# A change to a kernel

A Trainium2 kernel in raw Bass. Each change is traced through the code before it is run; then its result is given, and at the end why.

## The inputs

From the reference program:

~~~python
D_MODEL = 2048
BATCH = 1
SEQ = 512
DEPTH = 1
HEAD_DIM = 64
N_MIX_HEADS = D_MODEL // HEAD_DIM
MIX_WIDTH = N_MIX_HEADS * HEAD_DIM
A_HEADS = N_MIX_HEADS // 4
A_KV_HEADS = 2
A_WINDOW = 128
A_BLOCK = 128
B_HEADS = N_MIX_HEADS // 4
MOBA_BLOCK = 256
MOBA_TOPK = 3
MOBA_Q_CHUNK = 32
C_HEADS = N_MIX_HEADS - A_HEADS - B_HEADS
C_PATTERNS = ((128, 1), (512, 4), (2048, 16))
MEM_LEN = 256
X_HEADS = 4
X_HEAD_DIM = 128
X_WIDTH = X_HEADS * X_HEAD_DIM
D_FF = -(-8 * D_MODEL // (3 * 256)) * 256
EPS = 1e-5
SPLIT_WIDTHS = (A_HEADS * HEAD_DIM, A_KV_HEADS * HEAD_DIM, A_KV_HEADS * HEAD_DIM,
                B_HEADS * HEAD_DIM, B_HEADS * HEAD_DIM, B_HEADS * HEAD_DIM,
                C_HEADS * HEAD_DIM, C_HEADS * HEAD_DIM, C_HEADS * HEAD_DIM)
IN_WIDTH = sum(SPLIT_WIDTHS)
kernel_name = 'hybrid_swa_moba_dilated_trunk'
_drawn_inputs = setup_inputs
def setup_inputs(seed: int = 0) -> dict:
    key = jax.random.key(seed)
    ks = jax.random.split(key, 20)
    f32 = jnp.float32
    def w(k, fan_in, fan_out):
        return jax.random.normal(k, (DEPTH, fan_in, fan_out), f32) * fan_in ** -0.5
    def gain(k, n):
        return 1.0 + 0.02 * jax.random.normal(k, (DEPTH, n), f32)
    return {
        'x': jax.random.normal(ks[0], (BATCH, SEQ, D_MODEL), f32),
        'mem': jax.random.normal(ks[1], (BATCH, MEM_LEN, D_MODEL), f32),
        'norm_mix': gain(ks[2], D_MODEL),
        'w_in': w(ks[3], D_MODEL, IN_WIDTH),
        'sinks': 0.5 * jax.random.normal(ks[4], (DEPTH, A_HEADS), f32),
        'gain_a': gain(ks[5], A_HEADS * HEAD_DIM),
        'gain_b': gain(ks[6], B_HEADS * HEAD_DIM),
        'gain_c': gain(ks[7], C_HEADS * HEAD_DIM),
        'w_out': w(ks[8], MIX_WIDTH, D_MODEL),
        'norm_xattn': gain(ks[9], D_MODEL),
        'norm_mem': gain(ks[10], D_MODEL),
        'wq_x': w(ks[11], D_MODEL, X_WIDTH),
        'wk_x': w(ks[12], D_MODEL, X_WIDTH),
        'wv_x': w(ks[13], D_MODEL, X_WIDTH),
        'wo_x': w(ks[14], X_WIDTH, D_MODEL),
        'norm_ffn': gain(ks[15], D_MODEL),
        'w_gate': w(ks[16], D_MODEL, D_FF),
        'w_up': w(ks[17], D_MODEL, D_FF),
        'w_down': w(ks[18], D_FF, D_MODEL),
        'norm_final': 1.0 + 0.02 * jax.random.normal(ks[19], (D_MODEL,), f32),
    }
def setup_inputs(seed=0):
    import zlib
    import numpy as np
    out = dict(_drawn_inputs(seed))
    spreads = {}
    factors = {'sinks': 4.393,
     'gain_a': 7.423,
     'gain_b': 7.189,
     'gain_c': 5.29,
     'norm_xattn': 8.0,
     'norm_mem': 8.0,
     'norm_ffn': 4.946,
     'norm_final': 2.917}
    for name, (base, spread) in spreads.items():
        noise = np.random.default_rng([zlib.crc32(name.encode()), seed]).standard_normal(out[name].shape)
        drawn = base * np.exp(spread * noise) if base else spread * noise
        out[name] = __import__('jax').numpy.asarray(drawn.astype(out[name].dtype))
    for name, factor in factors.items():
        out[name] = (out[name] * factor).astype(out[name].dtype)
    return out
~~~

## The kernel

This version passes the check below. Parts that the changes do not touch are left out, as marked.

~~~python
from contextlib import ExitStack
import concourse.bass as bass
from concourse import mybir
F32 = mybir.dt.float32
F32R = mybir.dt.float32r
ACT = mybir.ActivationFunctionType
ALU = mybir.AluOpType
AX_X = mybir.AxisListType.X
P = 128
SEQ = 512
D_MODEL = 2048
KT = D_MODEL // P
TB = SEQ // P
HEAD_DIM = 64
MEM_LEN = 256
MB = MEM_LEN // P
X_HEADS = 4
D_FF = 5632
FT = D_FF // P
UT = 8
NJ = 4
# ... lines 22 to 29 left out
MIX_SCALE = HEAD_DIM ** -0.5
X_SCALE = float(P) ** -0.5
Q_V = 0
Q_BC = 6
Q_KA = Q_BC + BC_PAIRS
Q_VA = Q_KA + 1
Q_QA = Q_VA + 1
Q_OUT = Q_QA + 1
Q_MEM = Q_OUT + KT // 2
Q_XQ = Q_MEM + KT // NJ
Q_XO = Q_XQ + X_HEADS // 2
Q_FFN = Q_XO + 2
N_QUADS = Q_FFN + FT + 2 * NCH
G_MIX, G_OUT, G_X, G_MEM, G_FFN, G_FIN = (KT * n for n in range(6))
N_GAINS = 6 * KT
S_X, S_B, S_C, S_A, S_H1, S_MEM, S_H2, S_FIN = range(1, 9)
R_X, R_XCOL, R_B, R_C, R_A, R_H1, R_MEM, R_MEMCOL, R_H2, R_FIN = range(1, 11)
# ... lines 47 to 53 stand in the diff
        self.rows, self.cols, self.banks = rows, cols, banks
        self.widths = [0] * banks
        for _, _, w, c, _ in rows:
            self.widths[c // SEQ] = max(self.widths[c // SEQ], c % SEQ + w)
WINDOWED = Layout(
    rows=[(1, 0, 256, 0, 256), (2, 128, 256, 256, 256), (3, 256, 256, 512, 256), (0, 0, 128, 768, 384)],
    cols={0: (0, 0, 2), 1: (256, 1, 2), 2: (512, 2, 2), 3: (768, 3, 1)}, banks=2)
CAUSAL = Layout(
    rows=[(3, 0, 512, 0, 0), (2, 0, 384, 512, 128), (0, 0, 128, 896, 384), (1, 0, 256, 1024, 256)],
    cols={0: (0, 0, 4), 1: (512, 1, 3), 3: (896, 3, 1), 2: (1024, 2, 2)}, banks=3)
E_COLS = 1280
def build(nc, xT, memT, stream, gains, sinks, bias_table, identity, outT):
    with ExitStack() as ctx:
        def sb(stack, name, shape, dt=F32):
            return stack.enter_context(nc.sbuf_tensor(name, shape, dt))
        def sem(name):
            return ctx.enter_context(nc.semaphore(name))
        w_raw = sb(ctx, "w_raw", [P, NJ, UT * P])
        w_hi = sb(ctx, "w_hi", [P, NJ, UT * P], F32R)
        w_lo = sb(ctx, "w_lo", [P, NJ, UT * P], F32R)
# ... lines 74 to 79 left out
        proj_raw = sb(ctx, "proj_raw", [P, SEQ])
# ... lines 81 to 86 left out
        root_col = small[:, 1:5]
        rstd_col = small[:, 5:9]
# ... lines 89 to 108 left out
        with ExitStack() as later:
            h = sb(later, "h", [P, KT, SEQ])
            with ExitStack() as crossing:
                km_hi = sb(crossing, "km_hi", [P, X_HEADS, MEM_LEN], F32R)
                km_lo = sb(crossing, "km_lo", [P, X_HEADS, MEM_LEN], F32R)
                vm_hi = sb(crossing, "vm_hi", [P, MB, X_HEADS * P], F32R)
                vm_lo = sb(crossing, "vm_lo", [P, MB, X_HEADS * P], F32R)
                with ExitStack() as loading:
                    mem_raw = sb(loading, "mem_raw", [P, KT, MEM_LEN])
                    mem_hi = sb(loading, "mem_hi", [P, 4, MEM_LEN], F32R)
                    mem_lo = sb(loading, "mem_lo", [P, 4, MEM_LEN], F32R)
                    mem_rstd = sb(loading, "mem_rstd", [P, MEM_LEN])
                with ExitStack() as heads:
                    x_probs = sb(heads, "x_probs", [P, TB, MEM_LEN])
                    xpT_hi = sb(heads, "xpT_hi", [P, MB, SEQ], F32R)
                    xpT_lo = sb(heads, "xpT_lo", [P, MB, SEQ], F32R)
                    xq_hi = sb(heads, "xq_hi", [P, SEQ], F32R)
                    xq_lo = sb(heads, "xq_lo", [P, SEQ], F32R)
                    xo_hi = sb(heads, "xo_hi", [P, X_HEADS, SEQ], F32R)
                    xo_lo = sb(heads, "xo_lo", [P, X_HEADS, SEQ], F32R)
# ... lines 129 to 133 left out
        ps = ctx.enter_context(nc.psum_tensor("ps", [P, 8, SEQ], F32))
# ... lines 135 to 169 left out
        xq_raw_done = sem("xq_raw_done")
        xq_hi_done = sem("xq_hi_done")
        xq_lo_done = sem("xq_lo_done")
# ... lines 173 to 190 left out
        km_raw_done = sem("km_raw_done")
        km_hi_done = sem("km_hi_done")
        km_lo_done = sem("km_lo_done")
        vm_hi_done = sem("vm_hi_done")
        vm_lo_done = sem("vm_lo_done")
# ... lines 196 to 257 left out
        def _(pool):
# ... lines 259 to 282 left out
            def add_out_squares(slot, pair):
# ... lines 284 to 286 left out
                nc.gpsimd.tensor_tensor(squares[:, 0, :], one(vo, pair), one(vo, pair), ALU.mult).then_inc(out_squared, 1)
# ... lines 288 to 301 left out
            def scale_outs(done, event, inverse, first, count):
                pool.wait_ge(norm_ready, event)
                for t in range(first, first + count):
                    nc.gpsimd.tensor_tensor(vo[:, t, :], vo[:, t, :], inverse, ALU.mult).then_inc(done, 1)
# ... lines 306 to 318 left out
            add_squares(2 * KT, SLOT_MEM, MEM_LEN)
            clear_sum(SLOT_H2, S_H1, 6)
            add_squares(3 * KT, SLOT_H2, SEQ)
            clear_sum(SLOT_FIN, S_MEM, 7)
            add_squares(4 * KT, SLOT_FIN, SEQ)
            pool.wait_ge(norm_ready, R_FIN)
            for n in range(KT):
                if out_engine[n] == 1:
                    pool.wait_ge(gained, n + 1)
                    nc.gpsimd.tensor_tensor(h[:, n, :], h[:, n, :], rstd[:, :], ALU.mult).then_inc(out_ready[1], 1)
        @block.scalar
        def _(act):
# ... lines 331 to 336 left out
            act.dma_start(proj_raw[:, 0:P], identity).then_inc(tables_landed, 16)
            def split(q, j):
                act.wait_ge(w_landed[j], q * 16 + 16)
                passed(act, w_used[j], q)
                nc.scalar.activation(w_hi[:, j, :], w_raw[:, j, :], ACT.Copy).then_inc(w_hi_done[j], 1)
            def scaled_hi(k, src, column):
                nc.scalar.activation(one(act_hi, k), src, ACT.Copy, scale=gain_col(column, k)).then_inc(act_hi_done, 1)
# ... lines 344 to 350 left out
            def take_root(summed, event, dst, src, n_features, inverted=None):
                act.wait_ge(norm_summed, summed)
                passed(act, norm_ready, event - 1 if inverted is None else inverted)
                nc.scalar.activation(dst, src, ACT.Sqrt, bias=eps, scale=1.0 / n_features).then_inc(norm_root, 1)
            def k_hi(pair):
                for n in range(2):
                    act.wait_ge(proj_raw_done, k_event(pair))
                    nc.scalar.activation(k_twice[rows_of(n), n, :], proj_raw[rows_of(n), :], ACT.Copy)\
                        .then_inc(proj_hi_done[n], 1)
                for n in range(2):
                    last = nc.scalar.activation(k_twice[rows_of(1 - n), n, :], proj_raw[rows_of(n), :], ACT.Copy)
                last.then_inc(k_doubled, 1)
            def q_hi(pair):
                for n in range(2):
                    act.wait_ge(proj_raw_done, q_event(pair))
                    nc.scalar.activation(q_both[rows_of(n), n, :], proj_raw[rows_of(n), :], ACT.Copy)\
# ... lines 367 to 376 left out
            nc.scalar.activation(ident[:, :], proj_raw[:, 0:P], ACT.Copy).then_inc(ident_set, 1)
            for u in range(2 * NJ, NJ * (Q_BC + 1) + 3):
                split(u // NJ, u % NJ)
                if u == 9:
                    take_root(S_X, R_X, root[:, :], ps[:, 4, :], D_MODEL)
                    take_root(S_X, R_XCOL, root_col, ps[:, 5, 0:TB], D_MODEL)
                if u < NJ * Q_BC + NJ and u % 8 == 3:
# ... lines 384 to 386 left out
                    for b in range(TB):
                        slots = vo[:, NJ * group:NJ * (group + 1), b * P:(b + 1) * P]
                        nc.scalar.activation(slots, ps[:, 4 * (group % 2) + b, :].rearrange("p (s n) -> p s n", n=P),
                                             ACT.Copy, scale=rstd_col[:, b:b + 1]).then_inc(v_copied, 1)
# ... lines 391 to 393 left out
            def stage_v(pair):
# ... lines 395 to 400 left out
                for n in range(2):
                    last = nc.scalar.activation(v_both[n][:, :, rows_of(n)], v[:, :, rows_of(n)], ACT.Copy)
                last.then_inc(v_hi_done, 1)
            def stage_va():
# ... lines 405 to 407 left out
                for n in range(2):
                    last = nc.scalar.activation(v_both[n][:, :, rows_of(n)], v[:, :, rows_of(n)], ACT.Copy)
# ... lines 410 to 418 left out
            def normalized_hi(n, pair):
# ... lines 420 to 425 left out
                for i, _, w, c, _ in lay.rows:
                    nc.scalar.activation(probs_hi[:, c:c + w], probs[n][:, c:c + w], ACT.Copy,
                                         scale=row_inv[n][:, i:i + 1]).then_inc(probs_hi_done[n], 1)
            def turned_hi(n, pair, lay=None):
                lay = lay or layout(pair)
                for b in range(lay.banks):
                    act.wait_ge(turned[n][b], pair + 1)
                    w = lay.widths[b]
                    nc.scalar.activation(probsT_hi[:, b * SEQ:b * SEQ + w], ps[:, head_bank(n, b), :w], ACT.Copy)\
                        .then_inc(pT_hi_done[n][b], 1)
            def copy_out(n, pair):
# ... lines 437 to 441 left out
                nc.scalar.activation(dst, ps[rows_of(1 - n), head_bank(n, 2), :], ACT.Copy)\
# ... lines 443 to 469 left out
            def last_cycle(m):
                pair = BC_PAIRS + m
                turned_hi(1, pair - 1)
                for t in {2: range(6), 3: range(C_PAIRS, BC_PAIRS)}.get(m, ()):
                    if t % 8 == 0:
                        act.wait_ge(w_used[2 + t // 8], Q_QA + 1)
                    out_hi(t)
                copy_out(1, pair - 1)
                exponentials(0, pair, True)
                normalized_hi(0, pair)
                if m < 2:
                    split(Q_VA + m, 3)
                if m == 2:
                    for t in range(6, C_PAIRS):
                        out_hi(t)
                exponentials(1, pair, True)
                if m == 0:
                    take_root(S_B, R_B, root[:, :], ps[:, 4, :], B_PAIRS * P)
# ... lines 488 to 501 stand in the diff
                    copy_out(0, pair)
                    q_hi(pair + 1)
                else:
                    if m < 3:
                        q_hi(pair + 1)
                    copy_out(0, pair)
                    if m < 3:
                        split(*late)
            cycle(0)
            with act.Fori(1, BC_PAIRS) as pair:
                cycle(pair)
            for m in range(A_PAIRS):
                last_cycle(m)
            turned_hi(1, PAIRS - 1)
            split(Q_OUT + 1, 1)
            copy_out(1, PAIRS - 1)
# ... lines 518 to 524 left out
            take_root(S_A, R_A, root[:, :], ps[:, 5, :], A_PAIRS * P)
# ... lines 526 to 550 left out
            def mem_part(k):
                if k >= 4:
                    act.wait_ge(w_used[k % NJ], Q_MEM + k // NJ)
                nc.scalar.activation(mem_hi[:, k % 4, :], mem_raw[:, k, :], ACT.Copy,
                                     scale=gain_col(G_MEM, k)).then_inc(mem_hi_done, 1)
            act.wait_ge(mem_landed, 16)
            for k in range(4):
                mem_part(k)
            out_quad(KT // 2 - 1)
            act.wait_ge(w_used[3], Q_MEM)
            for k in range(KT):
                split(Q_MEM + 1 + k // NJ, k % NJ)
                if k + 4 < KT:
                    mem_part(k + 4)
                scaled_hi(k, h[:, k, :], G_X)
                square(2 * KT + k, mem_raw[:, k, :], MEM_LEN)
                if k == 7:
                    take_root(S_H1, R_H1, root[:, :], ps[:, 0, :], D_MODEL)
            def x_query_hi(n):
                act.wait_ge(xq_raw_done, n + 1)
                nc.scalar.activation(xq_hi[:, :], proj_raw[:, :], ACT.Copy).then_inc(xq_hi_done, 1)
            split(Q_XQ + 1, 0)
# ... lines 573 to 587 stand in the diff
                    last = nc.scalar.activation(x_probs[:, i, :], ps[:, 2 + i // 2, (i % 2) * MEM_LEN:(i % 2 + 1) * MEM_LEN],
                                                ACT.Exp, bias=neg_max[0][:, i:i + 1], accum_out=row_sum[0][:, i:i + 1])
                last.then_inc(x_exp, 1)
            def x_turned_hi(n):
                act.wait_ge(x_turned, n + 1)
                for b in range(MB):
                    nc.scalar.activation(xpT_hi[:, b, :], ps[:, 4 + b, :], ACT.Copy).then_inc(xpT_hi_done, 1)
            def x_out_hi(n):
                act.wait_ge(x_mixed, n + 1)
                nc.scalar.activation(xo_hi[:, n, :], ps[:, X_OUT_BANKS[n], :], ACT.Copy).then_inc(xo_hi_done, 1)
            split(Q_XQ + 1, 2)
            split(Q_XQ + 1, 3)
            x_exponentials(0)
            x_query_hi(1)
            for n in range(2):
                split(Q_XO, 2 * n)
# ... lines 604 to 619 stand in the diff
                scaled_hi(n, h[:, n, :], G_FFN)
                square_h(3 * KT + n, n)
                if n % CH == CH - 1:
                    split(Q_FFN, n // CH)
            def gate_up(c, f, q):
                tile = c * CH + f
                split(q + 1, 0)
                split(q + 1, 1)
                act.wait_ge(gate_scaled, tile + 1)
                nc.scalar.activation(gate_val[:, :], gate_val[:, :], ACT.Silu).then_inc(gate_silu, 1)
                split(q + 1, 2)
                split(q + 1, 3)
                own_wait(act, c)
                act.wait_ge(g_raw_done, tile + 1)
                nc.scalar.activation(one(g_hi, (c % 2) * CH + f), up_val[:, :], ACT.Copy).then_inc(g_hi_done, 1)
            for f in range(CH):
                if f == 0:
                    take_root(S_H2, R_H2, root[:, :], ps[:, 0, :], D_MODEL)
# ... lines 638 to 644 left out
            def gain_h(n):
                act.wait_ge(squared, 4 * KT + n + 1)
                nc.scalar.activation(h[:, n, :], h[:, n, :], ACT.Copy, scale=gain_col(G_FIN, n)).then_inc(gained, 1)
# ... lines 648 to 656 left out
            take_root(S_FIN, R_FIN, root[:, :], ps[:, 4, :], D_MODEL)
        @block.vector
        def _(dve):
            def split(q, j):
                dve.wait_ge(w_hi_done[j], q + 1)
                nc.vector.tensor_tensor(w_lo[:, j, :], w_raw[:, j, :], w_hi[:, j, :].bitcast(F32), ALU.subtract)\
                    .then_inc(w_lo_done[j], 1)
            def scaled_lo(event, k, src, column):
                dve.wait_ge(act_hi_done, event)
                nc.vector.scalar_tensor_tensor(act_lo[:, k, :], src, gain[:, column + k:column + k + 1],
                                               act_hi[:, k, :].bitcast(F32), ALU.mult, ALU.subtract)\
                    .then_inc(act_lo_done, 1)
# ... lines 669 to 672 left out
            for u in range(2 * NJ):
                split(u // NJ, u % NJ)
                dve.wait_ge(x_landed[u], 16)
                for k in (2 * u, 2 * u + 1):
                    scaled_lo(k + 1, k, x_raw[:, k, :], G_MIX)
            def stage_v(pair, src=None):
                dve.wait_ge(v_hi_done, pair + 1)
                v = (one(vo, pair) if src is None else src).rearrange("p (b n) -> p b n", n=P)
                for n in range(2):
                    last = nc.vector.tensor_tensor(v_both[n][:, :, rows_of(1 - n)], v[:, :, rows_of(n)],
                                                   v_both[n][:, :, rows_of(n)].bitcast(F32), ALU.subtract)
# ... lines 684 to 691 left out
            def proj_scaled(event, q, j, bank, scale):
# ... lines 693 to 695 left out
                return nc.vector.scalar_tensor_tensor(proj_raw[:, :], ps[:, bank, :], scale, rstd[:, :], ALU.mult, ALU.mult)
            def key(pair, q, bank=1):
                e = k_event(pair)
                proj_scaled(e, q, 1, bank, 1.0).then_inc(proj_raw_done, 1)
                for n in range(2):
                    dve.wait_ge(proj_hi_done[n], e)
                    nc.vector.tensor_tensor(k_lo[rows_of(n), :], proj_raw[rows_of(n), :],
                                            k_twice[rows_of(n), n, :].bitcast(F32), ALU.subtract)\
                        .then_inc(proj_lo_done[n], 1)
            def query(pair, q, j=3, bank=0):
# ... lines 706 to 708 left out
                for n in range(2):
                    dve.wait_ge(proj_hi_done[n], e)
                    nc.vector.tensor_tensor(q_both[rows_of(1 - n), n, :], proj_raw[rows_of(n), :],
                                            q_both[rows_of(n), n, :].bitcast(F32), ALU.subtract)\
                        .then_inc(proj_lo_done[n], 1)
            for u in range(2 * NJ, NJ * (Q_BC + 1) + 3):
                split(u // NJ, u % NJ)
                if u == 9:
                    invert(R_X, rstd[:, :], root[:, :])
                    invert(R_XCOL, rstd_col, root_col)
# ... lines 719 to 722 left out
            def maxima(n, pair, with_sink):
# ... lines 724 to 740 left out
                last = nc.vector.tensor_scalar(neg_max[n], row_max[n], -1.0, None, ALU.mult)
# ... lines 742 to 752 left out
            def normalized_lo(n, pair):
                counts = [in_register(dve, pair * TB + (m + 1)) for m in range(TB)]
                for m, (i, _, w, c, _) in enumerate(layout(pair).rows):
                    own_wait(dve, pair)
                    dve.wait_ge(probs_hi_done[n], counts[m])
                    last = nc.vector.scalar_tensor_tensor(probs_lo[:, c:c + w], probs[n][:, c:c + w], row_inv[n][:, i:i + 1],
                                                          probs_hi[:, c:c + w].bitcast(F32), ALU.mult, ALU.subtract)
                last.then_inc(probs_lo_done[n], 1)
            def turned_lo(n, pair, lay=None):
                lay = lay or layout(pair)
                for b in range(lay.banks):
                    dve.wait_ge(pT_hi_done[n][b], pair + 1)
                    w = lay.widths[b]
                    nc.vector.tensor_tensor(probsT_lo[:, b * SEQ:b * SEQ + w], ps[:, head_bank(n, b), :w],
                                            probsT_hi[:, b * SEQ:b * SEQ + w].bitcast(F32), ALU.subtract)\
                        .then_inc(pT_lo_done[n][b], 1)
            def out_lo(t):
                scaled_lo(KT + t + 1, t, vo[:, OUT_ORDER[t], :], G_OUT)
# ... lines 771 to 791 left out
            def last_cycle(m):
# ... lines 793 to 795 left out
                    for t in range(4):
                        out_lo(t)
                maxima(0, pair, True)
                add_out(1, pair - 1)
                maxima(1, pair, True)
                invert_sums(0, pair, True)
                if m == 3:
                    for t in range(C_PAIRS, BC_PAIRS):
                        out_lo(t)
                normalized_lo(0, pair)
                if m < 2:
                    split(Q_VA + m, 3)
                if m == 2:
                    for t in range(4, C_PAIRS):
                        out_lo(t)
                invert_sums(1, pair, True)
                if m == 0:
# ... lines 813 to 823 stand in the diff
                    split(*late)
                    split(Q_QA, 2)
                    add_out(0, pair)
                    query(pair + 1, Q_VA)
                else:
                    if m < 3:
                        query(pair + 1, Q_QA, 2 * m - 1, 2 - m)
                    add_out(0, pair)
                    if m < 3:
                        split(*late)
            cycle(0)
            with dve.Fori(1, BC_PAIRS) as pair:
                cycle(pair)
            for m in range(A_PAIRS):
                last_cycle(m)
            turned_lo(1, PAIRS - 1)
            split(Q_OUT + 1, 1)
# ... lines 841 to 845 left out
            for t in range(BC_PAIRS, PAIRS):
                nc.vector.tensor_tensor(vo[:, t, :], vo[:, t, :], root[:, :], ALU.mult).then_inc(out_scaled_a, 1)
# ... lines 848 to 869 left out
            def mem_part(k):
                dve.wait_ge(mem_hi_done, k + 1)
                nc.vector.scalar_tensor_tensor(mem_lo[:, k % 4, :], mem_raw[:, k, :], gain[:, G_MEM + k:G_MEM + k + 1],
                                               mem_hi[:, k % 4, :].bitcast(F32), ALU.mult, ALU.subtract)\
# ... lines 874 to 877 left out
            for k in range(KT):
# ... lines 879 to 881 left out
                scaled_lo(2 * KT + k + 1, k, h[:, k, :], G_X)
                if k == 7:
                    invert(R_H1, rstd[:, :], root[:, :])
                    dve.wait_ge(norm_ready, R_H1)
            def x_query_raw(n):
                dve.wait_ge(w_used[2 * (n % 2) + 1], Q_XQ + n // 2 + 1)
                passed(dve, xq_lo_done, n)
                if n == 1:
                    dve.wait_ge(km_lo_done, X_HEADS)
                nc.vector.scalar_tensor_tensor(proj_raw[:, :], ps[:, n % 2, :], X_SCALE, rstd[:, :], ALU.mult, ALU.mult)\
                    .then_inc(xq_raw_done, 1)
            def x_query_lo(n):
                dve.wait_ge(xq_hi_done, n + 1)
                nc.vector.tensor_tensor(xq_lo[:, :], proj_raw[:, :], xq_hi[:, :].bitcast(F32), ALU.subtract)\
                    .then_inc(xq_lo_done, 1)
            split(Q_XQ + 1, 0)
            split(Q_XQ + 1, 1)
            x_query_raw(0)
            x_query_lo(0)
            invert(R_MEM, mem_rstd[:, :], root[:, :MEM_LEN])
# ... lines 902 to 912 stand in the diff
                                        km_hi[:, n, :].bitcast(F32), ALU.subtract).then_inc(km_lo_done, 1)
            for n in range(X_HEADS):
                passed(dve, km_lo_done, n - 1)
                nc.vector.tensor_tensor(proj_raw[:, (n % 2) * MEM_LEN:(n % 2 + 1) * MEM_LEN], ps[:, 2 + n, :MEM_LEN],
                                        mem_rstd[:, :], ALU.mult).then_inc(km_raw_done, 1)
# ... lines 918 to 923 stand in the diff
                                        AX_X, ALU.max).then_inc(max_taken, 1)
                dve.wait_ge(max_taken, PAIRS * 2 * TB + n + 1)
                nc.vector.tensor_scalar(neg_max[0], row_max[0], -1.0, None, ALU.mult).then_inc(x_neg, 1)
            def x_normalize(n):
                dve.wait_ge(x_exp, n + 1)
                nc.vector.reciprocal(row_inv[0], row_sum[0]).then_inc(inv_done[0], 1)
                dve.wait_ge(inv_done[0], PAIRS + n + 1)
                for i in range(TB):
                    last = nc.vector.tensor_scalar(x_probs[:, i, :], x_probs[:, i, :], row_inv[0][:, i:i + 1], None,
                                                   ALU.mult)
                last.then_inc(x_ready, 1)
            def x_turned_lo(n):
                for b in range(MB):
                    dve.wait_ge(xpT_hi_done, MB * n + b + 1)
                    nc.vector.tensor_tensor(xpT_lo[:, b, :], ps[:, 4 + b, :], xpT_hi[:, b, :].bitcast(F32),
                                            ALU.subtract).then_inc(xpT_lo_done, 1)
            def x_out_lo(n):
# ... lines 941 to 961 stand in the diff
                        dve.wait_ge(w_used[n // CH], Q_XO + part + 1)
                    else:
                        dve.wait_ge(xo_summed, (part * KT + n) // CH * (CH - 1) + n % CH + 1)
                    add_to_h(n, XO_BANKS[part][n % len(XO_BANKS[part])])
            x_turned_lo(2)
            x_add(0, range(4))
            x_maxima(3)
# ... lines 969 to 978 stand in the diff
            x_add(0, range(12, 16))
# ... lines 980 to 990 stand in the diff
                split(q + 1, 1)
                dve.wait_ge(w_used[1], q + 1)
                passed(dve, g_lo_done, tile)
                nc.vector.tensor_tensor(gate_val[:, :], ps[:, 4 + f % 2, :], rstd[:, :], ALU.mult)\
                    .then_inc(gate_scaled, 1)
                split(q + 1, 2)
                dve.wait_ge(w_used[3], q + 1)
                nc.vector.tensor_tensor(up_val[:, :], ps[:, 6 + f % 2, :], rstd[:, :], ALU.mult).then_inc(up_scaled, 1)
                dve.wait_ge(up_scaled, tile + 1)
                dve.wait_ge(gate_silu, tile + 1)
                nc.vector.tensor_tensor(up_val[:, :], gate_val[:, :], up_val[:, :], ALU.mult).then_inc(g_raw_done, 1)
                split(q + 1, 3)
                dve.wait_ge(g_hi_done, tile + 1)
                slot = (c % 2) * CH + f
                nc.vector.tensor_tensor(one(g_lo, slot), up_val[:, :], one(g_hi, slot).bitcast(F32), ALU.subtract)\
                    .then_inc(g_lo_done, 1)
# ... lines 1007 to 1026 left out
            for n in range(KT):
                if out_engine[n] == 0:
                    dve.wait_ge(gained, n + 1)
                    nc.vector.tensor_tensor(h[:, n, :], h[:, n, :], rstd[:, :], ALU.mult).then_inc(out_ready[0], 1)
        @block.tensor
        def _(pe):
# ... lines 1033 to 1038 left out
            def feature_unit(q, j, bank, half, act_event=None, tiles=range(UT)):
                if tiles[0] == 0:
                    unit_ready(q, j)
                for t in tiles:
                    k = UT * half + t
                    if act_event is not None:
                        pe.wait_ge(act_lo_done, act_event + k + 1)
                    cols = slice(t * P, (t + 1) * P)
                    last = product(ps[:, bank, :], w_hi[:, j, cols], w_lo[:, j, cols], act_hi[:, k, :], act_lo[:, k, :],
                                   k == 0, k == KT - 1)
                if tiles[-1] == UT - 1:
                    last.then_inc(w_used[j], 1)
# ... lines 1051 to 1081 left out
            for j in range(NJ):
                if j == 2:
                    pe.wait_ge(v_copied, 3 * TB)
                feature_unit(Q_BC, j, (7, 0)[j // 2], j % 2)
# ... lines 1086 to 1134 left out
            def run(halves):
                for q, j, bank, half, tiles, event in halves:
                    feature_unit(q, j, bank, half, event, tiles)
# ... lines 1138 to 1158 left out
            FRONT, BACK = range(UT // 2), range(UT // 2, UT)
            def bc_fill(pair):
                q = fill_quad(pair)
                halves = [(q, j, 1 - j // 2, j % 2, tiles, None) for j in range(NJ) for tiles in (FRONT, BACK)]
                return halves[:1], halves[1:4], halves[4:6], halves[6:]
# ... lines 1164 to 1166 left out
            def turn_va():
                pe.wait_ge(va_raw_done, 1)
                for b in range(TB):
                    last = nc.tensor.transpose(ps[:, 1, b * P:(b + 1) * P], proj_raw[:, b * P:(b + 1) * P],
# ... lines 1171 to 1177 left out
            def halves_of(q, j, bank, half, event=None):
                return [(q, j, bank, half, tiles, event) for tiles in (FRONT, BACK)]
# ... lines 1180 to 1184 left out
            def out_pair(q, j, n, first):
                def half(m):
# ... lines 1187 to 1196 left out
                return [lambda: half(0), lambda: half(1)]
# ... lines 1198 to 1210 left out
            for half in out_pair(Q_OUT + 1, 1, 2, C_PAIRS) + out_pair(Q_OUT + 1, 2, 0, BC_PAIRS) \
                    + out_pair(Q_OUT + 1, 3, 2, BC_PAIRS):
                half()
            with pe.Fori(2, KT // 2) as g:
                for half in range(2):
                    for m in range(2):
                        if half == 0:
                            pe.wait_ge(h_added, g * 2 + (m - 1))
                        feature_unit(g + Q_OUT, 2 * half + m, m, half)
            for k in range(KT):
                j = k % NJ
                if k == NJ:
                    pe.wait_ge(h_added, KT)
                    pe.wait_ge(square_added, 2 * KT)
                    sum_squares(square_sum[:, SLOT_H1, :], 0)
                unit_ready(Q_MEM + k // NJ, j)
                pe.wait_ge(mem_lo_done, k + 1)
                m = k % 4
                for n in range(X_HEADS):
                    cols = slice(n * P, (n + 1) * P)
                    product(ps[:, 2 + n, :MEM_LEN], w_hi[:, j, cols], w_lo[:, j, cols], mem_hi[:, m, :], mem_lo[:, m, :],
                            k == 0, k == KT - 1)
                for b in range(MB):
                    tok = slice(b * P, (b + 1) * P)
# ... lines 1235 to 1245 stand in the diff
                for i in range(TB):
                    tok = slice(i * P, (i + 1) * P)
                    last = product(ps[:, 2 + i // 2, (i % 2) * MEM_LEN:(i % 2 + 1) * MEM_LEN], xq_hi[:, tok],
                                   xq_lo[:, tok], km_hi[:, n, :], km_lo[:, n, :], True, True)
                last.then_inc(x_scored, 1)
            def x_turn(n):
                pe.wait_ge(x_ready, n + 1)
                for b in range(MB):
                    for i in range(TB):
                        last = nc.tensor.transpose(ps[:, 4 + b, i * P:(i + 1) * P], x_probs[:, i, b * P:(b + 1) * P],
                                                   ident[:, :].bitcast(F32))
                last.then_inc(x_turned, 1)
            def x_mix(n):
                pe.wait_ge(xpT_lo_done, MB * (n + 1))
                pe.wait_ge(vm_lo_done, MB)
                if n >= 2:
                    pe.wait_ge(xo_lo_done, (1, 3)[n - 2])
                cols = slice(n * P, (n + 1) * P)
                for b in range(MB):
                    last = product(ps[:, X_OUT_BANKS[n], :], vm_hi[:, b, cols], vm_lo[:, b, cols], xpT_hi[:, b, :],
                                   xpT_lo[:, b, :], b == 0, b == MB - 1)
                last.then_inc(x_mixed, 1)
            pe.wait_ge(norm_root, R_H1)
            x_query(0)
            pe.wait_ge(square_added, 3 * KT)
            sum_squares(square_sum[:, SLOT_MEM, :MEM_LEN], 2, MEM_LEN, MEM_LEN, cols=(3, MEM_LEN, MB))
            x_query(1)
            x_scores(0)
            for n in range(2):
# ... lines 1275 to 1282 stand in the diff
                for n in tiles:
                    if n % CH == 0:
                        unit_ready(Q_XO + part, n // CH)
                    if n >= len(banks):
# ... lines 1287 to 1292 stand in the diff
                                       xo_hi[:, 2 * part + k, :], xo_lo[:, 2 * part + k, :], k == 0, k == 1)
                    last.then_inc(w_used[n // CH] if n % CH == CH - 1 else xo_summed, 1)
            x_turn(2)
            x_project(0, range(0, 4))
            x_scores(3)
            x_mix(2)
            x_project(0, range(4, 8))
            x_turn(3)
            x_project(0, range(8, 12))
            x_mix(3)
            x_project(0, range(12, 16))
            x_project(1, range(KT))
            def narrow_quads(q, r_hi, r_lo, slot, added):
                for u in range(2 * NJ):
                    j = u % NJ
                    unit_ready(q + u // NJ, j)
                    pe.wait_ge(h_added, added + max(0, 2 * u - 2))
# ... lines 1310 to 1315 left out
            def gate_up(c, f, q):
                tile = c * CH + f
                event = 3 * KT if isinstance(c, int) and f == 0 else None
                for half in range(2):
                    if half == 0:
                        passed(pe, gate_scaled, tile - 1)
                    feature_unit(q, half, 4 + f % 2, half, event)
# ... lines 1323 to 1325 left out
                for half in range(2):
                    if half == 0:
                        passed(pe, up_scaled, tile - 1)
                    feature_unit(q, 2 + half, 6 + f % 2, half)
# ... lines 1330 to 1358 left out
def weight_stream(np, w_in, w_out, wq, wk, wv, wo, w_gate, w_up, w_down):
    def tiles(w):
# ... lines 1361 to 1363 left out
    def features(w, n):
        return [unit([w[k, n] for k in range(UT * half, UT * half + UT)]) for half in range(2)]
# ... lines 1366 to 1372 left out
    qa = qa.reshape(D_MODEL, 2 * A_PAIRS, HEAD_DIM)[:, heads].reshape(D_MODEL, a_w)
# ... lines 1374 to 1377 left out
    for q, k, n in ((qb, kb, B_PAIRS), (qc, kc, C_PAIRS)):
        q, k = tiles(q), tiles(k)
        for p in range(n):
            units += features(k, p) + features(q, p)
    qa = tiles(qa)
    units += features(tiles(ka), 0) + features(qa, 0) + features(tiles(va), 0)
    for p in range(1, A_PAIRS):
        units += features(qa, p)
    rows_a = w_out[:a_w].reshape(2 * A_PAIRS, HEAD_DIM, D_MODEL)[heads].reshape(a_w, D_MODEL)
    o = tiles(np.concatenate([w_out[a_w + b_w:], w_out[a_w:a_w + b_w], rows_a]))
# ... lines 1388 to 1394 left out
    k3, v3 = wk.reshape(KT, P, X_HEADS * P), wv.reshape(KT, P, X_HEADS * P)
    units += [unit([k3[k], v3[k]]) for k in range(KT)]
    for n in range(X_HEADS):
        units += features(tiles(wq), n)
    def narrow(w, k0):
        return [unit([w[k0 + k, 2 * u + m] for m in range(2) for k in range(CH)]) for u in range(KT // 2)]
    o = tiles(wo)
    units += [unit([o[2 * part + k, 4 * u + m] for m in range(4) for k in range(2)]) for part in range(2) for u in range(4)]
    gate, up, down = tiles(w_gate), tiles(w_up), tiles(w_down)
# ... lines 1404 to 1411 left out
def kernel(x, mem, norm_mix, w_in, sinks, gain_a, gain_b, gain_c, w_out, norm_xattn, norm_mem,
# ... lines 1413 to 1433 left out
    outT = nc.dram_tensor("outT", (D_MODEL, SEQ), F32, kind="ExternalOutput").ap()
    build(nc, *args, outT)
    result = run_bass_kernel_spmd(nc, [arrays], core_ids=[0]).results[0]["outT"]
    return np.ascontiguousarray(result.T).reshape(1, SEQ, D_MODEL)
~~~

## The check

Each version is built for the chip and then run in the instruction-level simulator with its race detector on. The run must end, and the outputs must be finite and agree with the reference within bounds. A version can fail by a data race, a semaphore race, a deadlock, NaN or inf, wrong values, a read of memory that it has not written, or a refusal by the build. The simulator fills memory that was never written with NaN and refuses most reads of bytes that still belong to an earlier tile. The race detector takes semaphore waits and drains, with what follows from them, as order. Queue order serves between TensorE's matmuls and transposes, except in the row-tile case below; on another engine it does not order a compute instruction's write after an earlier compute instruction's read, whatever the distance. It also counts as data races, when nothing orders them, two engines on one PSUM bank and 32-partition quadrant, reads included; two matmuls from different row tiles of one tiling mode into one bank and quadrant; and two Pool instructions in which different Q7 cores both read or both write the same 16 partitions, the cores being counted from each operand's start partition. A wait on an engine's compute instruction covers its earlier compute instructions. Most reads of SBUF or PSUM bytes last written under another tensor's name are refused, padding included.

## Change 1, to the kernel above

~~~diff
--- before.py
+++ after.py
@@ -47,7 +47,7 @@
 SLOT_X, SLOT_B, SLOT_C, SLOT_A, SLOT_H1, SLOT_MEM, SLOT_H2, SLOT_FIN = 0, 1, 0, 1, 0, 1, 0, 1
 OUT_BANKS = (1, 0, 2, 3)
 X_OUT_BANKS = (6, 7, 6, 6)
-XO_BANKS = ((0, 1, 7), (2, 3, 0, 1))
+XO_BANKS = ((0, 1, 7), (2, 3, 0, 1, 6, 7))
 OUT_ORDER = [*range(B_PAIRS, BC_PAIRS), *range(B_PAIRS), *range(BC_PAIRS, PAIRS)]
 class Layout:
     def __init__(self, rows, cols, banks):
@@ -488,14 +488,11 @@
                     take_root(S_C, R_C, squares[:, 1, :], ps[:, 7, :], C_PAIRS * P, R_B - 1)
                 early, late = ((Q_QA, 0), (Q_OUT, 0), (Q_OUT, 2), (Q_OUT + 1, 0))[m], \
                     ((Q_QA, 1), (Q_OUT, 1), (Q_OUT, 3), (Q_OUT + 1, 1))[m]
-                if m != 2:
-                    split(*early)
                 turned_hi(0, pair)
-                if m == 2:
-                    split(*early)
                 if m == 0:
                     stage_va()
                 normalized_hi(1, pair)
+                split(*early)
                 if m == 0:
                     split(*late)
                     split(Q_QA, 2)
@@ -573,15 +570,15 @@
             split(Q_XQ + 1, 1)
             x_query_hi(0)
             take_root(S_MEM, R_MEM, root[:, :MEM_LEN], ps[:, 2, MEM_LEN:], D_MODEL)
-            take_root(S_MEM, R_MEMCOL, root_col[:, :MB], ps[:, 3, MEM_LEN:MEM_LEN + MB], D_MODEL)
+            take_root(S_MEM, R_MEMCOL, root_col[:, :MB], ps[:, 3, MEM_LEN:MEM_LEN + MB], D_MODEL, R_H1)
+            for n in range(X_HEADS):
+                act.wait_ge(km_raw_done, n + 1)
+                nc.scalar.activation(km_hi[:, n, :], proj_raw[:, (n % 2) * MEM_LEN:(n % 2 + 1) * MEM_LEN], ACT.Copy)\
+                    .then_inc(km_hi_done, 1)
             act.wait_ge(norm_ready, R_MEMCOL)
             for b in range(MB):
                 nc.scalar.activation(vm_hi[:, b, :], ps[:, 6 + b, :], ACT.Copy,
                                      scale=rstd_col[:, b:b + 1]).then_inc(vm_hi_done, 1)
-            for n in range(X_HEADS):
-                act.wait_ge(km_raw_done, n + 1)
-                nc.scalar.activation(km_hi[:, n, :], proj_raw[:, (n % 2) * MEM_LEN:(n % 2 + 1) * MEM_LEN], ACT.Copy)\
-                    .then_inc(km_hi_done, 1)
             def x_exponentials(n):
                 act.wait_ge(x_neg, n + 1)
                 for i in range(TB):
@@ -604,16 +601,16 @@
                 x_turned_hi(n)
                 x_exponentials(n + 1)
                 split(Q_XO, 2 * n + 1)
+                x_out_hi(n)
                 x_query_hi(n + 2)
-                x_out_hi(n)
             x_turned_hi(2)
+            split(Q_XO + 1, 0)
             x_exponentials(3)
             x_out_hi(2)
-            split(Q_XO + 1, 0)
             x_turned_hi(3)
             split(Q_XO + 1, 1)
+            split(Q_XO + 1, 2)
             x_out_hi(3)
-            split(Q_XO + 1, 2)
             split(Q_XO + 1, 3)
             for n in range(KT):
                 act.wait_ge(h_added, 2 * KT + n + 1)
@@ -813,11 +810,11 @@
                     proj_scaled(q_event(pair) + 1, Q_VA, 1, 1, 1.0).then_inc(va_raw_done, 1)
                 early, late = ((Q_QA, 0), (Q_OUT, 0), (Q_OUT, 2), (Q_OUT + 1, 0))[m], \
                     ((Q_QA, 1), (Q_OUT, 1), (Q_OUT, 3), (Q_OUT + 1, 1))[m]
-                split(*early)
                 turned_lo(0, pair)
                 if m == 0:
                     stage_v(BC_PAIRS, ps[:, 1, :])
                 normalized_lo(1, pair)
+                split(*early)
                 if m == 0:
                     invert(R_B, root[:, :], root[:, :])
                     invert(R_C, squares[:, 1, :], squares[:, 1, :])
@@ -902,11 +899,6 @@
             invert(R_MEMCOL, rstd_col[:, :MB], root_col[:, :MB])
             dve.wait_ge(norm_ready, R_MEMCOL)
             dve.wait_ge(xq_lo_done, 1)
-            for b in range(MB):
-                dve.wait_ge(vm_hi_done, b + 1)
-                nc.vector.scalar_tensor_tensor(vm_lo[:, b, :], ps[:, 6 + b, :], rstd_col[:, b:b + 1],
-                                               vm_hi[:, b, :].bitcast(F32), ALU.mult, ALU.subtract)\
-                    .then_inc(vm_lo_done, 1)
             def km_lo_half(n):
                 dve.wait_ge(km_hi_done, n + 1)
                 nc.vector.tensor_tensor(km_lo[:, n, :], proj_raw[:, (n % 2) * MEM_LEN:(n % 2 + 1) * MEM_LEN],
@@ -918,6 +910,11 @@
                 if n:
                     km_lo_half(n - 1)
             km_lo_half(X_HEADS - 1)
+            for b in range(MB):
+                dve.wait_ge(vm_hi_done, b + 1)
+                nc.vector.scalar_tensor_tensor(vm_lo[:, b, :], ps[:, 6 + b, :], rstd_col[:, b:b + 1],
+                                               vm_hi[:, b, :].bitcast(F32), ALU.mult, ALU.subtract)\
+                    .then_inc(vm_lo_done, 1)
             def x_maxima(n):
                 dve.wait_ge(x_scored, n + 1)
                 nc.vector.tensor_reduce(row_max[0], ps[:, 2:4, :].rearrange("p b (i n) -> p (b i) n", n=MEM_LEN),
@@ -941,21 +938,21 @@
                 dve.wait_ge(xo_hi_done, n + 1)
                 nc.vector.tensor_tensor(xo_lo[:, n, :], ps[:, X_OUT_BANKS[n], :], xo_hi[:, n, :].bitcast(F32), ALU.subtract)\
                     .then_inc(xo_lo_done, 1)
-            split(Q_XQ + 1, 2)
-            split(Q_XQ + 1, 3)
             x_maxima(0)
             x_query_raw(1)
+            split(Q_XQ + 1, 2)
             x_normalize(0)
             x_query_lo(1)
+            split(Q_XQ + 1, 3)
             for n in range(2):
                 split(Q_XO, 2 * n)
                 x_turned_lo(n)
                 x_maxima(n + 1)
                 x_normalize(n + 1)
                 split(Q_XO, 2 * n + 1)
+                x_out_lo(n)
                 x_query_raw(n + 2)
                 x_query_lo(n + 2)
-                x_out_lo(n)
             def x_add(part, tiles):
                 for n in tiles:
                     if n % CH == CH - 1:
@@ -969,10 +966,11 @@
             split(Q_XO + 1, 0)
             x_add(0, range(4, 6))
             x_normalize(3)
+            x_add(0, range(6, 7))
             x_out_lo(2)
-            x_add(0, range(6, 8))
+            x_add(0, range(7, 8))
+            x_turned_lo(3)
             split(Q_XO + 1, 1)
-            x_turned_lo(3)
             x_add(0, range(8, 12))
             split(Q_XO + 1, 2)
             x_out_lo(3)
@@ -980,11 +978,12 @@
             split(Q_XO + 1, 3)
             for n in range(KT):
                 x_add(1, [n])
-                if n:
-                    scaled_lo(3 * KT + n, n - 1, h[:, n - 1, :], G_FFN)
                 if n % CH == CH - 1:
                     split(Q_FFN, n // CH)
-            scaled_lo(4 * KT, KT - 1, h[:, KT - 1, :], G_FFN)
+                if n >= 4:
+                    scaled_lo(3 * KT + n - 3, n - 4, h[:, n - 4, :], G_FFN)
+            for n in range(KT - 4, KT):
+                scaled_lo(3 * KT + n + 1, n, h[:, n, :], G_FFN)
             def gate_up(c, f, q):
                 tile = c * CH + f
                 split(q + 1, 0)
@@ -1235,11 +1234,11 @@
                     last = product(ps[:, 6 + b, :], mem_hi[:, m, tok], mem_lo[:, m, tok], w_hi[:, j, X_HEADS * P:],
                                    w_lo[:, j, X_HEADS * P:], k == 0, k == KT - 1)
                 last.then_inc(w_used[j], 1)
-            def x_query(n, halves=(0, 1)):
+            def x_query(n, halves=(0, 1), tiles=range(UT)):
                 if n >= 2 and halves[0] == 0:
                     pe.wait_ge(xq_raw_done, n - 1)
                 for half in halves:
-                    feature_unit(Q_XQ + n // 2, 2 * (n % 2) + half, n % 2, half, 2 * KT if n == 0 else None)
+                    feature_unit(Q_XQ + n // 2, 2 * (n % 2) + half, n % 2, half, 2 * KT if n == 0 else None, tiles)
             def x_scores(n):
                 pe.wait_ge(xq_lo_done, n + 1)
                 pe.wait_ge(km_lo_done, X_HEADS)
@@ -1275,8 +1274,9 @@
                 x_query(n + 2, (0,))
                 x_turn(n)
                 x_scores(n + 1)
-                x_query(n + 2, (1,))
+                x_query(n + 2, (1,), FRONT)
                 x_mix(n)
+                x_query(n + 2, (1,), BACK)
             def x_project(part, tiles):
                 pe.wait_ge(xo_lo_done, 2 * part + 2)
                 banks = XO_BANKS[part]
@@ -1287,6 +1287,8 @@
                         pe.wait_ge(h_added, (1 + part) * KT + n + 1 - len(banks))
                     elif part == 1 and n == 2:
                         pe.wait_ge(h_added, 2 * KT)
+                    if part == 0 and n == 1:
+                        pe.wait_ge(xq_raw_done, X_HEADS)
                     for k in range(2):
                         cols = slice((n % CH * 2 + k) * P, (n % CH * 2 + k + 1) * P)
                         last = product(ps[:, banks[n % len(banks)], :], w_hi[:, n // CH, cols], w_lo[:, n // CH, cols],
~~~

### Trace

1. Hunks in order.
 - `XO_BANKS[1]` grows from four to six PSUM banks, adding 6 and 7.
 - ACT `last_cycle`: `split(*early)` moves behind `normalized_hi(1, pair)`.
 - ACT memory part: the root for `R_MEMCOL` waits on `R_H1`; the `km_hi` loop moves before `vm_hi`.
 - ACT heads: `x_out_hi(n)` before `x_query_hi(n + 2)`; the `Q_XO + 1` splits move.
 - DVE `last_cycle`: `split(*early)` moves behind `normalized_lo(1, pair)`.
 - DVE memory part: the `vm_lo` loop moves behind `km_lo`.
 - DVE heads: splits of `Q_XQ + 1` later, `x_out_lo(n)` before `x_query_raw(n + 2)`.
 - DVE projection: `x_out_lo(2)`, `x_turned_lo(3)`, splits and adds reordered; `scaled_lo` lags four tiles.
 - PE: `x_query` takes `tiles`, its second half is cut around `x_mix(n)`; `x_project` gains a wait on `xq_raw_done`.

2. Six banks. Part 1 tiles 0..15 take 2,3,0,1,6,7,2,3,0,1,6,7,2,3,0,1. Tiles 0 and 1 overwrite scores(3), read by `x_exponentials(3)`; PE passed `x_ready` 4 in `x_turn(3)`. Tile 2 waits `h_added` 32, so every part 0 add has left banks 0, 1 and 7. Does tile 4 hit bank 6 while `xo` of head 3 is read? `x_project(1)` opens with `xo_lo_done` 4, whose increment follows the ACT read. Tile 6 waits 32+6+1-6 = 33, the add of tile 0; tile 15 waits 42, the add of tile 9, also bank 1. `x_add` uses the same modulus. Closed.

3. What follows on banks 6 and 7? Up matmuls write `6 + f % 2` after both gate halves in PE order. Gate half 1 waits `act_lo_done` up to 48+16 = 64, issued on DVE after all part 1 adds. Bank 4 was released by `xpT_lo_done` 8. Closed.

4. Lagged `scaled_lo`. n=4 gives event 49, k=0; n=8 gives 53, k=4; n=15 gives 60, k=11; the last loop gives 61..64, k=12..15. All sixteen appear in order with event 3*KT+k+1. At n=3 DVE waits for the hi part of `Q_FFN` unit 0; ACT reaches it after `h_added` 36 and `w_used[0]`, both supplied. The printed `scaled_hi` has no wait on `act_lo_done`. No cycle.

5. Memory roots. `root_col` is separate from `root`; its last reader was the `R_XCOL` inversion, event 2, below `R_H1` = 6. Two root increments may now be queued together. Both come from ACT, whose queue the Trainium skill's PSUM page calls strict FIFO, and `norm_root` 7 is met only by the earlier instruction's increment. `take_root(S_C, ..., R_B - 1)` queues two increments alike. Could ACT read bank 3 while DVE reads banks 2 and 3 for `km`? DVE first waits `norm_ready` `R_MEMCOL`, which follows its inversion of the column root ACT produced from bank 3. The source wait inside `invert` is left out, but its operand is that root. Closed.

6. `km` before `vm`. ACT waits `km_raw_done` 1; DVE reaches `km_raw` without needing `vm_hi`. DVE n=1 writes raw half 1, then `km_lo_half(0)` waits `km_hi_done` 1; n=2 passes `km_lo_done` 1. After four, ACT runs `vm_hi` and DVE `vm_lo` behind `vm_hi_done` b+1, so banks 6 and 7 are read in turn. `x_mix(0)` still waits `vm_lo_done` 2. `x_query_raw(1)` waits `km_lo_done` 4 before overwriting `proj_raw`. Closed.

7. Cut query, n=0. PE: query(2) half 0, turn(0), scores(1), FRONT of unit 1 (k=8..11), mix(0) in bank 6, BACK (k=12..15). `unit_ready` runs in FRONT, `w_used[1]` rises in BACK, and the start flag is only at k=0. Bank 0 keeps its sum because mix(0) clears only its own bank. ACT's `split(Q_XO, 1)` needs BACK, hence mix(0), hence `xpT_lo_done` 2, which comes from `x_turned_hi(0)` and `x_turned_lo(0)`, both earlier in their queues. Then `x_out_hi(0)`, `x_out_lo(0)`, `x_query_raw(2)`, `x_query_hi(2)`, `x_query_lo(2)` chain forward. For n=1, scores(2) waits `xq_lo_done` 3, which DVE gives at the end of trip 0. No cycle.

8. Delayed `Q_XQ + 1` splits. PE first needs unit 2 in trip n=1; DVE splits it before `x_normalize(0)`, and unit 3 before the loop. ACT made the hi parts before `x_exponentials(0)`. `xq_hi` for query 2 waits `xq_raw_done` 3, itself behind BACK and thus scores(1). Closed.

9. `x_out_lo(1)` now precedes `x_query_raw(3)`. Can project tile 1 overwrite bank 1 too soon? `xo_lo_done` 2 no longer covers that read, but the new line `pe.wait_ge(xq_raw_done, X_HEADS)` does. Tile 0 uses bank 0, read by query 2 before `x_out_lo(1)`; tile 2 uses bank 7, released by `xo_lo_done` 2. DVE gives the fourth raw without needing projection output. Closed.

10. Part 0 interleave. ACT: turned(2), split 0, exp(3), out(2), turned(3), splits 1 and 2, out(3), split 3. Split 0 needs project tile 3, which needs add 0; DVE is there after turned_lo(2). Tile 7 needs `h_added` 21, add 4; DVE gives it after split 0. `x_add(6)` needs tile 6, `h_added` 20. `x_out_lo(2)` needs mix(2), before tile 4 on PE. Turn(3) follows tile 7 and needs `x_ready` 4, given before add 6. ACT split 2 needs tile 11, needing `h_added` 25, add 8; DVE does it after split 1, whose hi part ACT has finished. Mix(3) follows tile 11, then out_hi(3), out_lo(3), add 12, tile 15 (needs 29), split 3. No cycle.

11. `last_cycle`. Both engines keep the order of splits: m=0 gives (Q_QA,0), (Q_QA,1), (Q_QA,2). Could PE need `early` before it transposes head 0, so `turned_hi(0)` waits for ever? At m=2 the earlier code already made ACT's early hi after `turned_hi(0)`, so that unit follows the transposes. For m=0, 1, 3 the PE placement is in omitted lines. The unit must also precede nothing that `normalized_hi(1)` needs: it rewrites `probs_hi`, released by head 0's transposes, and takes an inverse from DVE computed before `split(*early)`. The printed tail after the cycles begins at `(Q_OUT + 1, 1)`, so unit 0 comes before that; its place on PE stays unseen. Nothing printed shows a cycle.

12. Weighing. Riskiest printed access is project tile 1 on bank 1, closed by `pe.wait_ge(xq_raw_done, X_HEADS)`; next is tile 4 on bank 6, closed by `pe.wait_ge(xo_lo_done, 2 * part + 2)`. The residue is a deadlock through the unseen placement of early units at m=0, 1 and 3. No printed line yields a fault, so the forecast is a pass.

Verdict before the run: it passes the check (chance of passing: 82 in 100).

### Result

The version passed the check.

## Why change 1 passed

A near version failed with a data race:

~~~text
PsumBankConflict: PSUM bank conflict (core 0): PE WRITE(ps) and the earlier DVE READ(ps) both use PSUM bank 1, partitions 0-31, and nothing orders them: the earlier instruction is DVE instruction #978 and engine PE is only synchronized with DVE instructions through #977.
[cut]
~~~

From that version to this one (the hunks that bear on the fault; 6 others are left out):

~~~diff
--- before.py
+++ after.py
@@ -1291,4 +1288,6 @@
                     elif part == 1 and n == 2:
                         pe.wait_ge(h_added, 2 * KT)
+                    if part == 0 and n == 1:
+                        pe.wait_ge(xq_raw_done, X_HEADS)
                     for k in range(2):
                         cols = slice((n % CH * 2 + k) * P, (n % CH * 2 + k + 1) * P)
~~~

The easiest place to break is PSUM bank 1. `x_query_raw(3)` reads it through `ps[:, n % 2, :]`, and tile 1 of `x_project(0, range(0, 4))` writes it, because `XO_BANKS[0]` is `(0, 1, 7)`.

In the first kernel `x_out_lo(n)` came last in the DVE trip. The wait `pe.wait_ge(xo_lo_done, 2 * part + 2)`, value 2 for part 0, therefore also covered `x_query_raw(3)`. With `x_out_lo(1)` moved ahead of it, the same wait stops one instruction short. `x_scores(3)`, whose `xq_lo_done` wait would cover the read, stands after tiles 0 to 3.

The new `pe.wait_ge(xq_raw_done, X_HEADS)` waits for all four raw queries before tile 1. Tile 0 needs nothing more: bank 0 was read by `x_query_raw(2)`, which DVE issues before `x_out_lo(1)`. Bank 7 was read by `x_out_lo(1)` itself.

The near version lacks that wait. Its message has a PE write on bank 1 against DVE #978, with PE synchronized through #977. Likely #978 is `x_query_raw(3)` and #977 is `x_out_lo(1)`; the message does not name them.

The rule is the check's: two engines on one PSUM bank and 32-partition quadrant need an order, and a wait covers only that instruction and earlier ones.

On a chip. No chip run of this version is shown, and a pass in the simulator leaves that open.

The trace in hindsight. The forecast was right. Step 9 decided it: "`xo_lo_done` 2 no longer covers that read", and the new wait does. That is exactly what the near version's message shows.

Recounted: tile 1 waits for `xq_raw_done` 4; part 1 tile 6 waits for 33 and tile 15 for 42, the add of tile 9, also on bank 1; part 0 tiles 7, 11 and 15 wait for 21, 25 and 29; the lagged events run 49 to 64.

Step 11 rested on left-out PE lines for the early units at m = 0, 1 and 3. The pass settles that no deadlock arises there in the simulator. Step 5 left the source wait inside `invert` unseen, and the pass reports no race there.

To carry over. When an engine's instructions are reordered, check for each moved increment which later-placed reads its waiters had been covering by accident, and whether the next PSUM write into those banks has a wait of its own.
